# A change to a kernel

A Trainium2 kernel in raw Bass. Each change is traced through the code before it is run; then its result is given, and at the end why.

## The inputs

From the reference program:

~~~python
D_MODEL = 1024
BATCH = 1
SEQ = 1024
DEPTH = 1
CHUNK = 64
S5_WIDTH = 512
S5_GROUP = 16
S5_GROUPS = S5_WIDTH // S5_GROUP
S5_STATE = 64
CONV_WIDTH = 512
CONV_K = 3
ATTN_HEADS = 8
HEAD_DIM = 64
ATTN_WIDTH = ATTN_HEADS * HEAD_DIM
Q_BLOCK = 128
N_BRANCH = 3
MIX_WIDTH = S5_WIDTH + CONV_WIDTH + ATTN_WIDTH
D_FF = 4 * D_MODEL
IN_WIDTH = S5_WIDTH + 3 * CONV_WIDTH + 3 * ATTN_WIDTH + ATTN_HEADS + N_BRANCH * D_MODEL
EPS = 1e-6
NEG_INF = -1e30
ATTN_HEADS_PER_GROUP = 8
DILATED_GROUPS = ((128, 1), (512, 4), (2048, 16))
N_DIL = len(DILATED_GROUPS)
ATTN_WIDTH_2 = ATTN_HEADS_PER_GROUP * HEAD_DIM
ROPE_DIM = HEAD_DIM // 4
ROPE_THETA = 500000.0
BLK = 128
SGU_CHUNK = 128
SGU_GROUPS = 8
SGU_WIDTH = D_MODEL // 2
SGU_GROUP_DIM = SGU_WIDTH // SGU_GROUPS
D_FF_2 = -(-8 * D_MODEL // (3 * 256)) * 256
QKV_COLS = 3 * N_DIL * ATTN_WIDTH_2
IN_COLS = QKV_COLS + 2 * SGU_WIDTH + 2 * D_MODEL
_drawn_inputs = setup_inputs
def setup_inputs(seed=0):
    out = dict(first_inputs(seed))
    for name, value in second_inputs(seed + 1).items():
        if name != "x":
            out[name + "_2"] = value
    return out
def setup_inputs(seed=0):
    import zlib
    import numpy as np
    out = dict(_drawn_inputs(seed))
    spreads = {}
    factors = {'b_gate': 8.0,
     's5_a_re': 64.0,
     's5_a_im': 112.008,
     's5_log_dt': 111.328,
     's5_b_re': 200.0,
     's5_b_im': 200.0,
     's5_c_re': 200.0,
     's5_c_im': 200.0,
     'norm1_g_2': 8.0,
     'sgu_ln_g_2': 61.824,
     'sgu_ln_b_2': 57.939,
     'b_spatial_2': 2.683,
     'norm2_g_2': 25.042,
     'final_g_2': 23.98}
    for name, (base, spread) in spreads.items():
        noise = np.random.default_rng([zlib.crc32(name.encode()), seed]).standard_normal(out[name].shape)
        drawn = base * np.exp(spread * noise) if base else spread * noise
        out[name] = __import__('jax').numpy.asarray(drawn.astype(out[name].dtype))
    for name, factor in factors.items():
        out[name] = (out[name] * factor).astype(out[name].dtype)
    return out
~~~

## The kernel

This version passes the check below. Parts that the changes do not touch are left out, as marked.

~~~python
from contextlib import ExitStack
import concourse.bass as bass
from concourse import mybir
F32 = mybir.dt.float32
F32R = mybir.dt.float32r
I32 = mybir.dt.int32
ALU = mybir.AluOpType
ACT = mybir.ActivationFunctionType
AX = mybir.AxisListType.X
P = 128
L = 1024
D = 1024
KT = D // P
HALF = 512
EPS = 1e-6
# ... lines 16 to 19 left out
DFF = 4 * D
O_U, O_X, O_B, O_C = 0, 512, 1024, 1536
O_Q, O_K, O_V, O_F, O_G = 2048, 2560, 3072, 3584, 3592
DFF2 = 2816
NDIL = 3
O2_QKV, O2_U, O2_V, O2_GA, O2_GB = 0, 4608, 5120, 5632, 6656
SC, NC = 8, 128
GB = 8
V_NORM = 0
V_BG = 7 * KT
# ... lines 30 to 46 left out
    def __init__(self, sem):
        self.sem, self.n = sem, 0
    def take(self, n):
        base = self.n
        self.n += n
        return base
def hybrid_kernel(nc, A, out, upto=99):
    ctx = ExitStack()
    with ctx:
        def sb(name, shape, dt=F32, at=ctx):
            return at.enter_context(nc.sbuf_tensor(name, shape, dt))
        def sig(name):
            return Signal(ctx.enter_context(nc.semaphore(name)))
        ps = ctx.enter_context(nc.psum_tensor("ps", [P, 8, HALF], F32))
        scratch = {n: nc.dram_tensor(n, s, F32).ap() for n, s in (
            ("x_keep", [P, KT, L]), ("y_keep", [3, P, 4, L]), ("dil_keep", [NDIL, L, HEADS, HD + 2]))}
# ... lines 63 to 67 left out
        ones = cst[:, 4 * P:5 * P]
# ... lines 69 to 74 left out
        rstd = sb("rstd", [P, L])
        bf = sb("bf", [P, 1])
        raw = [sb(f"raw{j}", [P, UNIT]) for j in range(2)]
# ... lines 78 to 83 stand in the diff
            at = ExitStack()
            made = [sb(n, s, d, at) for n, s, d in items]
            at.close()
            return made
# ... lines 88 to 106 left out
        at_big = ExitStack()
        big = sb("big", [P, KT, L], F32, at_big)
# ... lines 109 to 117 stand in the diff
        at_big.close()
        (COSR, SINR, Q2, K2, V2, rt, rp, PB2, PT2, OS, mx2) = phase([
# ... lines 120 to 134 left out
        s_hi, s_lo, s_begun = sig("unit_hi_ready"), sig("unit_lo_ready"), sig("unit_begun")
        pe_a, pe_b = sig("pe_tile_a"), sig("pe_tile_b")
        dve_a, dve_b, act_a, act_b = sig("dve_took_a"), sig("dve_took_b"), sig("act_took_a"), sig("act_took_b")
        dv, ac, po, pe_s = sig("dve_step"), sig("act_step"), sig("pool_step"), sig("pe_step")
        d_in, d_in2 = sig("loaded"), sig("loaded_more")
        d_out, d_out_pool = sig("stored"), sig("stored_by_gpsimd")
        d_const, d_vec = sig("constants_loaded"), sig("vectors_loaded")
        def unit_no(c, i=None, per=2):
            return c, i, per
        def upto_unit(u, off):
            c, i, per = u
            return c + off if i is None else per * i + (c + off)
        def load_unit(sp, u, src, shape):
            c, i, per = u
            if c >= 2:
# ... lines 150 to 158 stand in the diff
            if c >= 2:
                act.wait_ge(s_begun.sem, upto_unit(u, 0))
            nc.scalar.activation(whi[c % 2][:, :], raw[c % 2][:, :], ACT.Copy).then_inc(s_hi.sem, 1)
        def split_lo(pool, u):
            c, i, per = u
            if c >= N_UNITS and i is None:
                return
            pool.wait_ge(s_hi.sem, upto_unit(u, 1))
            nc.gpsimd.tensor_tensor(wlo[c % 2][:, :], raw[c % 2][:, :], whi[c % 2][:, :].bitcast(F32),
                                    ALU.subtract).then_inc(s_lo.sem, 1)
# ... lines 169 to 176 left out
        def unit_view(c, ks):
            cols = 1024 if ks == 4 else UNIT
            hi_lo = [w[c % 2][:, 0:cols].rearrange("p (k n) -> p k n", k=ks) for w in (whi, wlo)]
            return lambda a, k, lo, n: hi_lo[a][:, k, lo:lo + n]
        def feature_tiles(pe, u, ks, src, bank, waits, ready):
            w = unit_view(u[0], ks)
            pe.wait_ge(s_lo.sem, upto_unit(u, 1))
            for n in range(4):
                m, half = n // 2, n % 2
                for s, v in waits(n):
# ... lines 187 to 192 stand in the diff
            def __init__(self):
# ... lines 194 to 208 stand in the diff
            return b
        class LoadX(Stage):
            def __init__(self):
                super().__init__()
                self.a, self.da = pe_a.take(16), dve_a.take(16)
                self.i = (d_in.take(64), d_in2.take(64))
            def act(self, e):
                for t in range(8):
                    if t >= 2:
                        e.wait_ge(pe_a.sem, self.a + 2 * (t - 1))
                    e.dma_start(sq[:, t % 2, :], A["x"][0, t * P:(t + 1) * P, :]).then_inc((d_in, d_in2)[t % 2].sem, 16)
# ... lines 220 to 232 left out
            def dve(self, e):
                for n in range(16):
                    t, q = n // 2, n % 2
                    e.wait_ge(pe_a.sem, self.a + n + 1)
                    nc.vector.tensor_copy(big[:, 4 * q:4 * q + 4, t * P:(t + 1) * P],
                                          ps[:, n % 4, :].rearrange("p (k t) -> p k t", k=4)).then_inc(dve_a.sem, 1)
        class Vectors(Stage):
            def __init__(self):
                super().__init__()
                self.p, self.d = pe_s.take(1), dv.take(1)
            def pe(self, e):
                self.begin(e)
                e.wait_ge(d_vec.sem, 16 * 10)
                nc.tensor.transpose(ps[:, 4, 0:V_N], ht[0:V_N, 0, 0:P], ident[0:V_N, 0:V_N]).then_inc(pe_s.sem, 1)
            def dve(self, e):
# ... lines 248 to 348 stand in the diff
                d_out.take(16)
            def act(self, e):
# ... lines 351 to 369 stand in the diff
                                                   in1=rstd[:, :], op0=ALU.mult, op1=ALU.mult).then_inc(dv.sem, 1)
                for n in range(16):
                    e.wait_ge(pe_a.sem, self.a + n + 1)
# ... lines 373 to 379 stand in the diff
                    t, q = n // 2, n % 2
                    if n >= 4:
                        e.wait_ge(dve_a.sem, self.da + n - 3)
                    for j in range(4):
                        last = nc.tensor.transpose(ps[:, n % 4, j * P:(j + 1) * P],
# ... lines 385 to 429 stand in the diff
            def __init__(self, w_in, gate_col, w_branch, bias):
                super().__init__()
                self.w_in, self.gate_col, self.wb, self.bias = w_in, gate_col, w_branch, bias
                nb = self.nb = len(w_branch)
                self.u = take_units(8 * nb)
                self.a, self.b = pe_a.take(16 * nb), pe_b.take(16 * nb)
# ... lines 436 to 443 stand in the diff
                return 8 * i + (self.d[b] + (n - 3 if b == 1 else 2 * n - 6))
# ... lines 445 to 450 left out
            def act(self, e):
                self.begin(e)
                for b in range(self.nb):
# ... lines 454 to 465 stand in the diff
                            nc.scalar.activation(bcur[:, :], vecs[:, bass.ds(2 * i + (self.bias + 8 * b), 2)],
                                                 ACT.Copy).then_inc(ac.sem, 1)
                        split_hi(e, unit_no(self.u + 8 * b + 1, i))
                        for n in range(4):
                            if n == 0 and self.bias is not None:
                                e.wait_ge(ac.sem, i + (self.ac + self.per * b + 5))
# ... lines 472 to 475 left out
                            else:
                                nc.scalar.activation(
                                    gate[:, n, :], ps[:, n, :], ACT.Sigmoid,
# ... lines 479 to 496 stand in the diff
                            e.wait_ge(act_a.sem, 4 * i + (self.aa + 16 * b + n + 1))
                            e.wait_ge(pe_b.sem, 4 * i + (self.b + 16 * b + n + 1))
# ... lines 499 to 501 left out
                            else:
                                nc.vector.tensor_tensor(gate[:, n, :], gate[:, n, :], ps[:, 4 + n, :],
                                                        ALU.mult).then_inc(dv.sem, 1)
# ... lines 505 to 521 stand in the diff
                self.u = take_units(n * (self.g + 1))
# ... lines 523 to 528 stand in the diff
                return [unit_no(first + j, i, per) for j in range(self.g + 1)]
            def slots(self, e, ups, down):
# ... lines 531 to 533 left out
                with e.Fori(0, pairs) as i:
                    for c in range(2):
                        us = self.units_of(c, i)
# ... lines 537 to 546 left out
            def at(base, step, c, i):
                return base + step * c if i is None else 2 * step * i + (base + step * c)
            def sp(self, e):
                def col(c, i):
                    return 256 * c if i is None else e.snap(512 * i + 256 * c)
                def ups(c, i, us):
                    for w, u in zip(self.ups, us):
                        load_unit(e, u, w[:, bass.ds(col(c, i), 256)].rearrange("(k p) n -> p k n", p=P), (KT, 256))
# ... lines 555 to 560 stand in the diff
                    split_hi(e, (us[0][0] + 1,) + us[0][1:])
                    for n in range(4):
                        if not (i is None and c == 0):
                            e.wait_ge(dv.sem, self.at(self.d, 8, c - 1, i) + (2 * n + 1))
                        e.wait_ge(pe_a.sem, self.at(self.a, 4 * self.g, c, i) + (n + 1))
                        nc.scalar.activation(fr[:, n, :], ps[:, n, :], ACT.Relu if self.g == 1 else ACT.Silu
                                             ).then_inc(act_a.sem, 1)
                    if self.g == 2:
                        split_hi(e, (us[1][0] + 1,) + us[1][1:])
                def down(c, i, u):
# ... lines 571 to 580 stand in the diff
                        e.wait_ge(dv.sem, self.at(self.d, 8, c, i) + (2 * n + 2))
                        nc.gpsimd.tensor_tensor(f_lo[:, c % 2, n // 2, (n % 2) * HALF:(n % 2 + 1) * HALF],
                                                fv[:, n % 2, :],
                                                f_hi[:, c % 2, n // 2, (n % 2) * HALF:(n % 2 + 1) * HALF].bitcast(F32),
                                                ALU.subtract).then_inc(po.sem, 1)
                def down(c, i, u):
                    split_lo(e, (u[0] + 1,) + u[1:])
                self.slots(e, ups, down)
            def dve(self, e):
# ... lines 590 to 604 left out
                def down(c, i, u):
                    for t in range(16):
                        m, half = t // 2, t % 2
                        e.wait_ge(pe_b.sem, self.at(self.b, 16, c, i) + (t + 1))
                        e.wait_ge(dve_b.sem, self.at(self.db, 16, c, i) + (t - 15))
                        dst = big[:, m, half * HALF:(half + 1) * HALF]
# ... lines 611 to 624 stand in the diff
                    w = unit_view(u[0], 2)
                    e.wait_ge(s_lo.sem, upto_unit(u, 1))
                    e.wait_ge(po.sem, self.at(self.o, 4, c, i) + 5)
                    for t in range(16):
                        m, half = t // 2, t % 2
                        e.wait_ge(dve_b.sem, self.at(self.db, 16, c, i) + (t - 3))
# ... lines 631 to 642 left out
            def __init__(self):
                super().__init__()
                self.u = take_units(2)
                self.a, self.aa = pe_a.take(16), act_a.take(16)
                self.out = d_out.take(64)
# ... lines 648 to 722 left out
                    e.dma_start(scratch["y_keep"][0, :, f, :], YA[:, :]).then_inc(d_out.sem, 16)
# ... lines 724 to 966 left out
            def __init__(self):
                super().__init__()
                self.u = take_units(6)
                self.a, self.aa = pe_a.take(24), act_a.take(8)
                self.d = dv.take(1 + 2 * 14)
                self.out = d_out.take(16)
# ... lines 973 to 989 left out
                e.dma_start(scratch["y_keep"][1], cacc[:, :, :]).then_inc(d_out.sem, 16)
            def pool(self, e):
                for k in range(6):
                    split_lo(e, unit_no(self.u + k + 1))
# ... lines 994 to 1028 left out
            def __init__(self):
                super().__init__()
                self.u = take_units(1)
                self.a, self.d, self.c = pe_a.take(2), dv.take(6), ac.take(3)
# ... lines 1033 to 1044 left out
            def pool(self, e):
                split_lo(e, unit_no(self.u + 1))
# ... lines 1047 to 1102 left out
                    e.dma_start(scratch["y_keep"][2], Yc[:, :, :]).then_inc(d_out.sem, 16)
            def pool(self, e):
                for k in range(3):
                    split_lo(e, unit_no(self.u + k + 1))
# ... lines 1107 to 1203 left out
        class Rope(Stage):
            def __init__(self):
                super().__init__()
                self.i, self.d, self.c = d_in.take(16), dv.take(10), ac.take(3)
# ... lines 1208 to 1215 left out
            def dve(self, e):
# ... lines 1217 to 1231 left out
                step(nc.vector.tensor_scalar(ang, ang, 3.1415925, -3.1415925, ALU.min, ALU.max))
                e.wait_ge(ac.sem, self.c + 2)
                step(nc.vector.tensor_scalar(ang2, ang2, -1.0, 1.5707963267948966, ALU.mult, ALU.add))
                step(nc.vector.tensor_scalar(SINR[:, :], SINR[:, :], c_rsgn, None, ALU.mult))
        class Dilated(Stage):
            def __init__(self, g, hg):
                super().__init__()
                self.g, self.hg, self.dil = g, hg, (1, 4, 8)[g]
                self.prev = [(b > 0, b % 2 == 1, False)[g] for b in range(8)]
                self.u = take_units(3)
                self.a, self.da = pe_a.take(16 + 8), dve_a.take(16 + 8)
# ... lines 1243 to 1245 left out
            def sp(self, e):
                for k in range(3):
                    c = O2_QKV + 1536 * k + 512 * self.g + 256 * self.hg
                    load_unit(e, unit_no(self.u + k), w_cols(A["w_in_2"][0], 0, c, KT, 256), (KT, 256))
            def act(self, e):
                self.begin(e)
                for k in range(3):
                    split_hi(e, unit_no(self.u + k + 1))
                for b in range(8):
                    lo = 0 if self.prev[b] else P
                    e.wait_ge(dve_a.sem, self.da + 16 + b + 1)
                    if b >= 2:
                        e.wait_ge(pe_b.sem, self.b + b - 1)
                    for h in range(4):
                        last = nc.scalar.activation(
# ... lines 1261 to 1264 left out
            def pool(self, e):
                for k in range(3):
                    split_lo(e, unit_no(self.u + k + 1))
                dst = scratch["dil_keep"][self.g][:, 4 * self.hg:4 * self.hg + 4, :]
                for b in range(8):
                    e.wait_ge(dv.sem, self.d + 32 + b + 1)
                    s, st = ((b * P, 1), (b // 2 + 4 * P * (b % 2), 4), (b, 8))[self.g]
                    e.dma_start(dst[s:s + st * (P - 1) + 1:st], OS[:, b, :, :]).then_inc(d_out_pool.sem, 16)
            def dve(self, e):
                self.begin(e)
                dil = self.dil
                for k, X in enumerate((Q2, K2)):
                    for n in range(4):
                        j, half = n // 2, n % 2
# ... lines 1279 to 1311 left out
                for b in range(8):
# ... lines 1313 to 1324 left out
                    e.wait_ge(pe_s.sem, self.p + b + 1)
                    nc.vector.tensor_copy(OS[:, b, :, 0:HD], ps[:, 6 + b % 2, 0:256].rearrange("p (h n) -> p h n", h=4)
                                          ).then_inc(dv.sem, 1)
            def pe(self, e):
                self.begin(e)
                for k in range(2):
                    feature_tiles(e, unit_no(self.u + k), KT, H, 0,
                                  lambda n: [(dve_a, self.da + 4 * (k - 1) + n + 1)] if k else [], pe_a)
                u = unit_no(self.u + 2)
                w = unit_view(u[0], KT)
                e.wait_ge(s_lo.sem, upto_unit(u, 1))
# ... lines 1336 to 1382 left out
            def __init__(self):
                super().__init__()
                self.i = (d_in.take(64), d_in2.take(64))
                self.d, self.c = dv.take(8 * 16), ac.take(8)
                self.a, self.da = pe_a.take(8), dve_a.take(8)
                d_out.take(16)
# ... lines 1389 to 1398 left out
                e.dma_start(scratch["y_keep"][0], Yd[:, :, :]).then_inc(d_out.sem, 16)
# ... lines 1400 to 1483 left out
                e.dma_start(scratch["y_keep"][1], gu[:, :, :]).then_inc(d_out.sem, 16)
            def pool(self, e):
                for k in range(4):
                    split_lo(e, unit_no(self.u + k + 1))
# ... lines 1488 to 1547 left out
        w_branch = A["w_branch"][0]
        stages = []
        def add(stage, stores=True):
            if isinstance(stage, S5):
                stage.close()
# ... lines 1553 to 1558 stand in the diff
        add(Norm(V_NORM))
        add(S5())
        add(Conv())
# ... lines 1562 to 1587 stand in the diff
        def _(sp):
            sp.dma_start(cst[:, :], A["constants"]).then_inc(d_const.sem, 16)
# ... lines 1590 to 1655 left out
~~~

## The check

Each version is built for the chip and then run in the instruction-level simulator with its race detector on. The run must end, and the outputs must be finite and agree with the reference within bounds. A version can fail by a data race, a semaphore race, a deadlock, NaN or inf, wrong values, a read of memory that it has not written, or a refusal by the build. The simulator fills memory that was never written with NaN and refuses most reads of bytes that still belong to an earlier tile. The race detector takes semaphore waits and drains, with what follows from them, as order. Queue order serves between TensorE's matmuls and transposes, except in the row-tile case below; on another engine it does not order a compute instruction's write after an earlier compute instruction's read, whatever the distance. It also counts as data races, when nothing orders them, two engines on one PSUM bank and 32-partition quadrant, reads included; two matmuls from different row tiles of one tiling mode into one bank and quadrant; and two Pool instructions in which different Q7 cores both read or both write the same 16 partitions, the cores being counted from each operand's start partition. A wait on an engine's compute instruction covers its earlier compute instructions. Most reads of SBUF or PSUM bytes last written under another tensor's name are refused, padding included.

## Change 1, to the kernel above

~~~diff
--- before.py
+++ after.py
@@ -78,6 +78,8 @@
         whi = [sb(f"whi{j}", [P, UNIT], F32R) for j in range(2)]
         wlo = [sb(f"wlo{j}", [P, UNIT], F32R) for j in range(2)]
         h_hi = sb("h_hi", [P, KT, L], F32R)
+        with ExitStack() as at_low:
+            xh = sb("xh", [P, KT, L], F32, at_low)
         h_lo = sb("h_lo", [P, KT, L], F32R)
         H = (h_hi, h_lo)
         def phase(items):
@@ -109,9 +111,8 @@
         (y_hi, y_lo, yt, gate, bcur) = phase([
             ("y_hi", [P, 4, L], F32R), ("y_lo", [P, 4, L], F32R),
             ("yt", [P, 2, L], F32), ("gate", [P, 4, HALF], F32), ("bcur", [P, 2], F32)])
-        (xr, sq, ssp, ht) = phase([
-            ("xr", [P, KT, L], F32), ("sq", [P, 2, L], F32),
-            ("ssp", [P, L], F32), ("ht", [P, 2, L], F32)])
+        (xr, sq, ht) = phase([
+            ("xr", [P, KT, L], F32), ("sq", [P, 3, L], F32), ("ht", [P, 2, L], F32)])
         (f_hi, f_lo, fr, fv) = phase([
             ("f_hi", [P, 2, 2, L], F32R), ("f_lo", [P, 2, 2, L], F32R),
             ("fr", [P, 4, HALF], F32), ("fv", [P, 2, HALF], F32)])
@@ -150,9 +151,9 @@
                 sp.wait_ge(s_lo.sem, upto_unit(u, -1))
             k, n = shape
             sp.dma_start(raw[c % 2][:, 0:k * n].rearrange("p (k n) -> p k n", k=k), src).then_inc(ld[c % 2].sem, 16)
-        def split_hi(act, u):
+        def split_hi(act, u, early=False):
             c, i, per = u
-            if c >= N_UNITS and i is None:
+            if i is None and (c >= N_UNITS or (c in early_units and not early)):
                 return
             half = 16 * (c // 2 + 1)
             act.wait_ge(ld[c % 2].sem, half if i is None else 8 * per * i + half)
@@ -187,6 +188,24 @@
                     pe.wait_ge(s.sem, v)
                 mm3(ps[:, bank + n, :], lambda a, k: w(a, k, m * P, P),
                     lambda b, k: src[b][:, k, half * HALF:(half + 1) * HALF], ks, n == 0).then_inc(ready.sem, 1)
+        def first_tiles(pe, u, src, waits, ready, kwait):
+            w = unit_view(u[0], KT)
+            pe.wait_ge(s_lo.sem, upto_unit(u, 1))
+            for n in range(4):
+                for s, v in waits(n):
+                    pe.wait_ge(s.sem, v)
+            for k in range(KT):
+                kwait(k)
+                for n in range(4):
+                    m, half = n // 2, n % 2
+                    for q, (a, b) in enumerate(((0, 0), (0, 1), (1, 0))):
+                        last = nc.tensor.matmul(ps[:, n, :], w(a, k, m * P, P),
+                                                src[b][:, k, half * HALF:(half + 1) * HALF],
+                                                start=(k == 0 and q == 0), stop=(k == KT - 1 and q == 2))
+                        if k == 0 and n == 0 and q == 0:
+                            last.then_inc(s_begun.sem, 1)
+                    if k == KT - 1:
+                        last.then_inc(ready.sem, 1)
         compute_signals = [pe_a, pe_b, dve_a, dve_b, act_a, act_b, dv, ac, po, pe_s, d_in, d_in2]
         marks = [{}, {}]
         class Stage:
@@ -194,15 +213,16 @@
                 self.after = [(x, n) for x, n in marks[-1].items() if n and marks[-2].get(x, 0) != n]
             def close(self, stores=True):
                 marks.append({x: x.n for x in compute_signals + ([d_out, d_out_pool] if stores else [])})
-            def begin(self, e):
+            def begin(self, e, stores=True):
                 for x, n in self.after:
-                    e.wait_ge(x.sem, n)
+                    if stores or x not in (d_out, d_out_pool):
+                        e.wait_ge(x.sem, n)
             def sp(self, e): pass
             def act(self, e): pass
             def pool(self, e): pass
             def dve(self, e): pass
             def pe(self, e): pass
-        units = [0]
+        units, early_units = [0], []
         def take_units(n):
             b = units[0]
             units[0] += n
@@ -248,101 +268,104 @@
                 e.wait_ge(pe_s.sem, self.p + 1)
                 nc.vector.tensor_copy(vecs[:, :], ps[:, 4, 0:V_N]).then_inc(dv.sem, 1)
         class Rstd:
-            def __init__(self):
-                self.a, self.d, self.p = ac.take(9), dv.take(10), pe_s.take(1)
-            def act(self, e):
+            def __init__(self, bank):
+                self.bank = bank
+                self.a, self.d, self.p = ac.take(9), dv.take(2), pe_s.take(8)
+            def act(self, e, final):
                 for k in range(KT):
-                    if k >= 2:
-                        e.wait_ge(dv.sem, self.d + k - 1)
-                    nc.scalar.activation(sq[:, k % 2, :], big[:, k, :], ACT.Square).then_inc(ac.sem, 1)
-                e.wait_ge(dv.sem, self.d + 9)
+                    for x, n in final(k):
+                        e.wait_ge(x.sem, n)
+                    if k >= 3:
+                        e.wait_ge(pe_s.sem, self.p + k - 2)
+                    nc.scalar.activation(sq[:, k % 3, :], big[:, k, :], ACT.Square).then_inc(ac.sem, 1)
+                e.wait_ge(dv.sem, self.d + 1)
                 nc.scalar.activation(rstd[:, :], rstd[:, :], ACT.Sqrt).then_inc(ac.sem, 1)
             def dve(self, e):
+                e.wait_ge(pe_s.sem, self.p + 8)
+                nc.vector.tensor_scalar(rstd[:, :], ps[:, self.bank:self.bank + 2, :].rearrange("p a n -> p (a n)"),
+                                        1.0 / D, EPS, ALU.mult, ALU.add).then_inc(dv.sem, 1)
+                e.wait_ge(ac.sem, self.a + 9)
+                nc.vector.reciprocal(rstd[:, :], rstd[:, :]).then_inc(dv.sem, 1)
+                e.wait_ge(dv.sem, self.d + 2)
+            def pe(self, e):
                 for k in range(KT):
                     e.wait_ge(ac.sem, self.a + k + 1)
-                    if k == 0:
-                        nc.vector.tensor_copy(ssp[:, :], sq[:, 0, :]).then_inc(dv.sem, 1)
-                    else:
-                        e.wait_ge(dv.sem, self.d + k)
-                        nc.vector.tensor_tensor(ssp[:, :], ssp[:, :], sq[:, k % 2, :], ALU.add).then_inc(dv.sem, 1)
-                e.wait_ge(pe_s.sem, self.p + 1)
-                nc.vector.tensor_scalar(rstd[:, :], ps[:, 4:6, :].rearrange("p a n -> p (a n)"), 1.0 / D, EPS,
-                                        ALU.mult, ALU.add).then_inc(dv.sem, 1)
-                e.wait_ge(ac.sem, self.a + 9)
-                nc.vector.reciprocal(rstd[:, :], rstd[:, :]).then_inc(dv.sem, 1)
-                e.wait_ge(dv.sem, self.d + 10)
-            def pe(self, e):
-                e.wait_ge(dv.sem, self.d + 8)
-                for half in range(2):
-                    last = nc.tensor.matmul(ps[:, 4 + half, :], ones, ssp[:, half * HALF:(half + 1) * HALF],
-                                            start=True, stop=True)
-                last.then_inc(pe_s.sem, 1)
+                    for half in range(2):
+                        last = nc.tensor.matmul(ps[:, self.bank + half, :], ones,
+                                                sq[:, k % 3, half * HALF:(half + 1) * HALF],
+                                                start=k == 0, stop=k == KT - 1)
+                    last.then_inc(pe_s.sem, 1)
         def vec(row, k):
             return vecs[:, row + k:row + k + 1]
+        def after_a(k):
+            return max(2 * k, 1)
+        def after_b(k):
+            return min(2 * k + 3, 2 * KT)
+        def in_pairs(a, b):
+            for k in range(KT):
+                a(k)
+                if k:
+                    b(k - 1)
+            b(KT - 1)
         class Norm(Stage):
-            def __init__(self, row):
+            def __init__(self, row, post=None, x=None, x_in=None, final=None, bank=4, keep=False):
                 super().__init__()
-                self.row, self.r = row, Rstd()
-                self.a, self.d, self.o = ac.take(8), dv.take(8), po.take(8)
+                self.row, self.post, self.x, self.x_in, self.final, self.keep = row, post, x, x_in, final, keep
+                if post is not None:
+                    self.r0, self.d0 = Rstd(bank), dv.take(16)
+                self.r = Rstd(4)
+                self.a, self.d = ac.take(8), dv.take(16)
+                early_units.append(units[0] + 1)
+                self.next_unit = units[0]
+                if keep:
+                    d_out.take(16)
+            def ready(self, k):
+                return [(dv, self.d + after_b(k))]
             def act(self, e):
-                self.begin(e)
-                self.r.act(e)
+                if self.final is None:
+                    self.begin(e)
+                final = self.final or (lambda k: [])
+                if self.post is not None:
+                    self.r0.act(e, final)
+                    final = lambda k: [(dv, self.d0 + after_b(k))]
+                self.r.act(e, final)
+                if self.keep:
+                    e.dma_start(scratch["x_keep"], big[:, :, :]).then_inc(d_out.sem, 16)
                 for k in range(KT):
-                    e.wait_ge(dv.sem, self.d + k + 1)
+                    e.wait_ge(dv.sem, self.d + after_a(k))
                     nc.scalar.activation(h_hi[:, k, :], ht[:, k % 2, :], ACT.Copy).then_inc(ac.sem, 1)
+                    if k == 4:
+                        split_hi(e, unit_no(self.next_unit + 1), early=True)
             def dve(self, e):
-                self.begin(e)
+                if self.final is None:
+                    self.begin(e)
+                if self.post is not None:
+                    self.r0.dve(e)
+                    e.wait_ge(d_in.sem, self.x_in + 16)
+                    def scale(k):
+                        nc.vector.scalar_tensor_tensor(out=big[:, k, :], in0=big[:, k, :], scalar=vec(self.post, k),
+                                                       in1=rstd[:, :], op0=ALU.mult, op1=ALU.mult).then_inc(dv.sem, 1)
+                    def add_x(k):
+                        e.wait_ge(dv.sem, self.d0 + after_a(k))
+                        nc.vector.tensor_tensor(big[:, k, :], big[:, k, :], self.x[:, k, :], ALU.add).then_inc(dv.sem, 1)
+                    in_pairs(scale, add_x)
                 self.r.dve(e)
-                for k in range(KT):
+                def normed(k):
                     if k >= 2:
-                        e.wait_ge(po.sem, self.o + k - 1)
+                        e.wait_ge(dv.sem, self.d + after_b(k - 2))
                     nc.vector.scalar_tensor_tensor(out=ht[:, k % 2, :], in0=big[:, k, :], scalar=vec(self.row, k),
                                                    in1=rstd[:, :], op0=ALU.mult, op1=ALU.mult).then_inc(dv.sem, 1)
-            def pool(self, e):
-                self.begin(e)
-                for k in range(KT):
+                def low(k):
                     e.wait_ge(ac.sem, self.a + k + 1)
-                    nc.gpsimd.tensor_tensor(h_lo[:, k, :], ht[:, k % 2, :], h_hi[:, k, :].bitcast(F32),
-                                            ALU.subtract).then_inc(po.sem, 1)
+                    nc.vector.tensor_tensor(h_lo[:, k, :], ht[:, k % 2, :], h_hi[:, k, :].bitcast(F32),
+                                            ALU.subtract).then_inc(dv.sem, 1)
+                in_pairs(normed, low)
             def pe(self, e):
-                self.begin(e)
+                if self.final is None:
+                    self.begin(e)
+                if self.post is not None:
+                    self.r0.pe(e)
                 self.r.pe(e)
-        class Residual(Stage):
-            def __init__(self, row, keep=True):
-                super().__init__()
-                self.row, self.keep = row, keep
-                self.r = Rstd() if row is not None else None
-                self.d = dv.take(8 + (8 if self.r else 0))
-                self.i = d_in.take(16)
-                if keep:
-                    d_out.take(16)
-            def act(self, e):
-                self.begin(e)
-                e.dma_start(xr[:, :, :], scratch["x_keep"]).then_inc(d_in.sem, 16)
-                if self.r:
-                    self.r.act(e)
-                if self.keep:
-                    e.wait_ge(dv.sem, self.d + (16 if self.r else 8))
-                    e.wait_ge(d_in.sem, self.i + 16)
-                    e.dma_start(scratch["x_keep"], big[:, :, :]).then_inc(d_out.sem, 16)
-            def dve(self, e):
-                self.begin(e)
-                n = 0
-                if self.r:
-                    self.r.dve(e)
-                    for k in range(KT):
-                        nc.vector.scalar_tensor_tensor(out=big[:, k, :], in0=big[:, k, :], scalar=vec(self.row, k),
-                                                       in1=rstd[:, :], op0=ALU.mult, op1=ALU.mult).then_inc(dv.sem, 1)
-                    n = KT
-                e.wait_ge(d_in.sem, self.i + 16)
-                for k in range(KT):
-                    if n:
-                        e.wait_ge(dv.sem, self.d + k + 1)
-                    nc.vector.tensor_tensor(big[:, k, :], big[:, k, :], xr[:, k, :], ALU.add).then_inc(dv.sem, 1)
-            def pe(self, e):
-                self.begin(e)
-                if self.r:
-                    self.r.pe(e)
         class Store0(Stage):
             def __init__(self):
                 super().__init__()
@@ -351,19 +374,17 @@
                 self.begin(e)
                 e.dma_start(scratch["x_keep"], big[:, :, :]).then_inc(d_out.sem, 16)
         class Final(Stage):
-            def __init__(self):
+            def __init__(self, final):
                 super().__init__()
-                self.r = Rstd()
+                self.final, self.r = final, Rstd(0)
                 self.d, self.a, self.da = dv.take(8), pe_a.take(16), dve_a.take(16)
                 d_out.take(16 * 8)
             def act(self, e):
-                self.begin(e)
-                self.r.act(e)
+                self.r.act(e, self.final)
                 for t in range(8):
                     e.wait_ge(dve_a.sem, self.da + 2 * t + 2)
                     e.dma_start(out[0, t * P:(t + 1) * P, :], xr[:, t, :]).then_inc(d_out.sem, 16)
             def dve(self, e):
-                self.begin(e)
                 self.r.dve(e)
                 for k in range(KT):
                     nc.vector.scalar_tensor_tensor(out=big[:, k, :], in0=big[:, k, :], scalar=vec(V_NORM + 6 * KT, k),
@@ -373,7 +394,6 @@
                     nc.vector.tensor_copy(xr[:, n // 2, (n % 2) * HALF:(n % 2 + 1) * HALF],
                                           ps[:, n % 4, :]).then_inc(dve_a.sem, 1)
             def pe(self, e):
-                self.begin(e)
                 self.r.pe(e)
                 e.wait_ge(dv.sem, self.d + 8)
                 for n in range(16):
@@ -385,45 +405,53 @@
                                                    big[:, 4 * q + j, t * P:(t + 1) * P], ident)
                     last.then_inc(pe_a.sem, 1)
         class Out(Stage):
-            def __init__(self, w):
+            def __init__(self, w, merge, add_x):
                 super().__init__()
-                self.w = w
+                self.w, self.merge, self.add_x = w, merge, add_x
                 self.u, self.a, self.da = take_units(4), pe_a.take(16), dve_a.take(16)
-                self.ac, self.o = ac.take(8), po.take(8)
+                self.ac, self.d, self.x_in = ac.take(8), dv.take(8), d_in.take(16)
+            def final(self, k):
+                return [(dve_a, self.da + 2 * k + 2)]
             def sp(self, e):
                 for j in range(4):
                     load_unit(e, unit_no(self.u + j), w_cols(self.w, 0, 256 * j, KT, 256), (KT, 256))
             def act(self, e):
-                self.begin(e)
+                e.wait_ge(pe_a.sem, self.a)
                 for k in range(KT):
+                    e.wait_ge(dv.sem, self.merge.final(k))
                     nc.scalar.activation(h_hi[:, k, :], big[:, k, :], ACT.Copy).then_inc(ac.sem, 1)
+                e.wait_ge(pe_b.sem, self.merge.b + 16 * self.merge.nb)
+                e.dma_start(xr[:, :, :], scratch["x_keep"]).then_inc(d_in.sem, 16)
                 with e.Fori(0, 2) as i:
                     for j in range(2):
                         split_hi(e, unit_no(self.u + 1 + j, i))
             def pool(self, e):
-                self.begin(e)
-                for k in range(KT):
-                    e.wait_ge(ac.sem, self.ac + k + 1)
-                    nc.gpsimd.tensor_tensor(h_lo[:, k, :], big[:, k, :], h_hi[:, k, :].bitcast(F32),
-                                            ALU.subtract).then_inc(po.sem, 1)
                 with e.Fori(0, 2) as i:
                     for j in range(2):
                         split_lo(e, unit_no(self.u + 1 + j, i))
             def dve(self, e):
-                self.begin(e)
+                for k in range(KT):
+                    e.wait_ge(ac.sem, self.ac + k + 1)
+                    nc.vector.tensor_tensor(h_lo[:, k, :], big[:, k, :], h_hi[:, k, :].bitcast(F32),
+                                            ALU.subtract).then_inc(dv.sem, 1)
+                e.wait_ge(dv.sem, self.d + 8)
+                if self.add_x:
+                    e.wait_ge(d_in.sem, self.x_in + 16)
                 with e.Fori(0, 2) as i:
                     for n in range(8):
                         e.wait_ge(pe_a.sem, 8 * i + (self.a + n + 1))
-                        k = n // 2
-                        nc.vector.tensor_copy(big[:, bass.ds(4 * i + k, 1), (n % 2) * HALF:(n % 2 + 1) * HALF],
-                                              ps[:, n % 4, :].unsqueeze(1)).then_inc(dve_a.sem, 1)
+                        at = (slice(None), bass.ds(4 * i + n // 2, 1), slice((n % 2) * HALF, (n % 2 + 1) * HALF))
+                        if self.add_x:
+                            nc.vector.tensor_tensor(big[at], ps[:, n % 4, :].unsqueeze(1), xr[at], ALU.add
+                                                    ).then_inc(dve_a.sem, 1)
+                        else:
+                            nc.vector.tensor_copy(big[at], ps[:, n % 4, :].unsqueeze(1)).then_inc(dve_a.sem, 1)
             def pe(self, e):
-                self.begin(e)
-                e.wait_ge(po.sem, self.o + 8)
-                with e.Fori(0, 2) as i:
-                    for j in range(2):
-                        feature_tiles(e, unit_no(self.u + j, i), KT, H, 0,
-                                      lambda n: [(dve_a, 8 * i + (self.da + 4 * j + n - 3))], pe_a)
+                first_tiles(e, unit_no(self.u), H, lambda n: [], pe_a,
+                            lambda k: e.wait_ge(dv.sem, self.d + k + 1))
+                for j in range(1, 4):
+                    feature_tiles(e, unit_no(self.u + j), KT, H, 0,
+                                  lambda n: [(dve_a, self.da + 4 * j + n - 3)], pe_a)
         def w_cols(w, row0, col0, ks, n):
             return w[row0:row0 + ks * P, col0:col0 + n].rearrange("(k p) n -> p k n", p=P)
         class Merge(Stage):
@@ -436,8 +464,10 @@
                 self.aa = act_a.take(16 * nb)
                 self.d = [dv.take(16 if b == 0 else 32) for b in range(nb)]
                 self.per = 4 if bias is None else 8
-                self.ac, self.o = ac.take(self.per * nb), po.take(4 * nb)
+                self.ac, self.lo = ac.take(self.per * nb), dve_a.take(4 * nb)
                 self.i = (d_in.take(32 * nb), d_in2.take(32 * nb))
+            def final(self, k):
+                return self.d[-1] + 4 * (k + 1)
             def taken(self, b, i, n):
                 if b == 0:
                     return 4 * i + (self.d[0] + n - 3)
@@ -454,12 +484,15 @@
                     for k in range(4):
                         n = 4 * b + k
                         if n >= 2:
-                            e.wait_ge(po.sem, self.o + n - 1)
-                        if n >= 4 and k == 0:
+                            e.wait_ge(dve_a.sem, self.lo + n - 1)
+                        e.dma_start(yt[:, k % 2, :], scratch["y_keep"][b, :, k, :]).then_inc((d_in, d_in2)[k % 2].sem, 16)
+                        if k == 0:
+                            continue
+                        if k == 1 and b:
                             e.wait_ge(pe_b.sem, self.b + 16 * b)
-                        e.dma_start(yt[:, k % 2, :], scratch["y_keep"][b, :, k, :]).then_inc((d_in, d_in2)[k % 2].sem, 16)
-                        e.wait_ge((d_in, d_in2)[k % 2].sem, self.i[k % 2] + 16 * (n // 2 + 1))
-                        nc.scalar.activation(y_hi[:, k, :], yt[:, k % 2, :], ACT.Copy).then_inc(ac.sem, 1)
+                        for kk in (0, 1) if k == 1 else (k,):
+                            e.wait_ge((d_in, d_in2)[kk % 2].sem, self.i[kk % 2] + 16 * ((4 * b + kk) // 2 + 1))
+                            nc.scalar.activation(y_hi[:, kk, :], yt[:, kk % 2, :], ACT.Copy).then_inc(ac.sem, 1)
                     with e.Fori(0, 4) as i:
                         if self.bias is not None:
                             e.wait_ge(act_a.sem, 4 * i + (self.aa + 16 * b))
@@ -479,18 +512,17 @@
                                     bias=bcur[:, n // 2:n // 2 + 1]).then_inc(act_a.sem, 1)
                         split_hi(e, unit_no(self.u + 8 * b + 2, i))
             def pool(self, e):
-                self.begin(e)
                 for b in range(self.nb):
-                    for k in range(4):
-                        e.wait_ge(ac.sem, self.ac + self.per * b + k + 1)
-                        nc.gpsimd.tensor_tensor(y_lo[:, k, :], yt[:, k % 2, :], y_hi[:, k, :].bitcast(F32),
-                                                ALU.subtract).then_inc(po.sem, 1)
                     with e.Fori(0, 4) as i:
                         split_lo(e, unit_no(self.u + 8 * b + 1, i))
                         split_lo(e, unit_no(self.u + 8 * b + 2, i))
             def dve(self, e):
                 self.begin(e)
                 for b in range(self.nb):
+                    for k in range(4):
+                        e.wait_ge(ac.sem, self.ac + self.per * b + k + 1)
+                        nc.vector.tensor_tensor(y_lo[:, k, :], yt[:, k % 2, :], y_hi[:, k, :].bitcast(F32),
+                                                ALU.subtract).then_inc(dve_a.sem, 1)
                     with e.Fori(0, 4) as i:
                         for n in range(4):
                             dst = big[:, bass.ds(2 * i + n // 2, 1), (n % 2) * HALF:(n % 2 + 1) * HALF]
@@ -505,17 +537,19 @@
                                 e.wait_ge(dv.sem, 8 * i + (self.d[b] + 2 * n + 1))
                                 nc.vector.tensor_tensor(dst, dst, gate[:, n, :].unsqueeze(1), ALU.add).then_inc(dv.sem, 1)
             def pe(self, e):
-                self.begin(e)
+                self.begin(e, stores=False)
                 for b in range(self.nb):
-                    e.wait_ge(po.sem, self.o + 4 * b + 4)
                     with e.Fori(0, 4) as i:
                         feature_tiles(e, unit_no(self.u + 8 * b, i), KT, H, 0,
                                       lambda n: [(act_a, 4 * i + (self.aa + 16 * b + n - 3))], pe_a)
+                        e.wait_ge(dve_a.sem, self.lo + 4 * b + 4)
                         feature_tiles(e, unit_no(self.u + 8 * b + 1, i), 4, (y_hi, y_lo), 4,
                                       lambda n: [(dv, self.taken(b, i, n))], pe_b)
         class FeedForward(Stage):
-            def __init__(self, ups, down, width):
+            def __init__(self, ups, down, width, norm, onto_x, load_x=False):
                 super().__init__()
+                self.norm, self.onto_x, self.stored = norm, onto_x, d_out.n
+                self.x_in = d_in.take(16) if load_x else None
                 self.ups, self.down, self.n = ups, down, width // 256
                 self.g = len(ups)
                 n = self.n
@@ -523,6 +557,8 @@
                 self.a, self.b = pe_a.take(4 * self.g * n), pe_b.take(16 * n)
                 self.aa, self.db, self.d = act_a.take(4 * n), dve_b.take(16 * n), dv.take(8 * n)
                 self.o = po.take(4 * n + 1)
+            def final(self, k):
+                return [(po, self.o + 4 * self.n + 1), (dve_b, self.db + 16 * (self.n - 1) + 2 * k + 2)]
             def units_of(self, c, i):
                 per = 2 * (self.g + 1)
                 first = self.u + self.g + (self.g + 1) * c
@@ -555,6 +591,10 @@
                 def down(c, i, u):
                     load_unit(e, u, self.down[bass.ds(col(c, i), 256), :].rearrange("(k p) n -> p k n", p=P), (2, D))
                 self.slots(e, ups, down)
+                if self.x_in is not None:
+                    e.wait_ge(d_out.sem, self.stored)
+                    e.wait_ge(pe_a.sem, self.a + 4 * self.g * self.n)
+                    e.dma_start(xh[:, :, :], scratch["x_keep"]).then_inc(d_in.sem, 16)
             def act(self, e):
                 self.begin(e)
                 def ups(c, i, us):
@@ -571,10 +611,16 @@
                     split_hi(e, (u[0] + 1,) + u[1:])
                 self.slots(e, ups, down)
             def pool(self, e):
-                self.begin(e)
-                nc.gpsimd.memset(big[:, :, :], 0.0).then_inc(po.sem, 1)
+                split_lo(e, unit_no(self.u + 1))
+                self.begin(e)
+                if self.onto_x:
+                    nc.gpsimd.memset(fv[:, 0, 0:1], 0.0).then_inc(po.sem, 1)
+                else:
+                    e.wait_ge(d_out.sem, self.stored)
+                    nc.gpsimd.memset(big[:, :, :], 0.0).then_inc(po.sem, 1)
                 def ups(c, i, us):
-                    split_lo(e, (us[0][0] + 1,) + us[0][1:])
+                    if not (c == 0 and i is None):
+                        split_lo(e, (us[0][0] + 1,) + us[0][1:])
                     if self.g == 2:
                         split_lo(e, (us[1][0] + 1,) + us[1][1:])
                     for n in range(4):
@@ -611,14 +657,17 @@
                         nc.vector.tensor_tensor(dst, dst, ps[:, 4 + t % 4, :], ALU.add).then_inc(dve_b.sem, 1)
                 self.slots(e, ups, down)
             def pe(self, e):
-                self.begin(e)
                 def ups(c, i, us):
                     first = i is None and c == 0
-                    if self.g == 1:
+                    if first:
+                        first_tiles(e, us[0], H, lambda n: [], pe_a,
+                                    lambda k: [e.wait_ge(x.sem, n) for x, n in self.norm.ready(k)])
+                    elif self.g == 1:
                         feature_tiles(e, us[0], KT, H, 0, lambda n: [(act_a, self.at(self.aa, 4, c, i) + (n - 3))], pe_a)
                     else:
                         feature_tiles(e, us[0], KT, H, 0,
-                                      lambda n: [] if first else [(dv, self.at(self.d, 8, c, i) + (2 * n - 7))], pe_a)
+                                      lambda n: [(dv, self.at(self.d, 8, c, i) + (2 * n - 7))], pe_a)
+                    if self.g == 2:
                         feature_tiles(e, us[1], KT, H, 0,
                                       lambda n: [(act_a, self.at(self.aa, 4, c, i) + (n + 1))], pe_a)
                 def down(c, i, u):
@@ -1553,6 +1602,7 @@
             else:
                 stage.close(stores)
             stages.append(stage)
+            return stage
         add(LoadX())
         add(Vectors())
         add(Store0(), False)
@@ -1562,26 +1612,23 @@
         add(Decay())
         for hg in range(2):
             add(Attention(hg))
-        add(Merge(A["w_in"][0], [O_G + D * b for b in range(3)], [w_branch[512 * b:512 * b + 512] for b in range(3)], V_BG))
-        add(Out(A["w_out"][0]))
-        add(Residual(V_NORM + KT), False)
-        add(Norm(V_NORM + 2 * KT))
-        add(FeedForward([A["w_ff1"][0]], A["w_ff2"][0], DFF))
-        add(Residual(V_NORM + 3 * KT), False)
-        add(Norm(V_NORM + 4 * KT))
+        merge = add(Merge(A["w_in"][0], [O_G + D * b for b in range(3)],
+                          [w_branch[512 * b:512 * b + 512] for b in range(3)], V_BG))
+        mixed = add(Out(A["w_out"][0], merge, add_x=False))
+        norm = add(Norm(V_NORM + 2 * KT, post=V_NORM + KT, x=xr, x_in=mixed.x_in, final=mixed.final, keep=True), False)
+        ff = add(FeedForward([A["w_ff1"][0]], A["w_ff2"][0], DFF, norm, onto_x=False, load_x=True))
+        add(Norm(V_NORM + 4 * KT, post=V_NORM + 3 * KT, x=xh, x_in=ff.x_in, final=ff.final, bank=0, keep=True))
         add(Rope())
         for g in range(NDIL):
             for hg in range(2):
                 add(Dilated(g, hg))
         add(Combine())
         add(Spatial())
-        add(Merge(A["w_in_2"][0], [O2_GA, O2_GB], [A["w_proj_attn_2"][0], A["w_proj_sgu_2"][0]], None))
-        add(Out(A["w_out_2"][0]))
-        add(Residual(None), False)
-        add(Norm(V_NORM + 5 * KT))
-        add(FeedForward([A["w_ffn_gate_2"][0], A["w_ffn_up_2"][0]], A["w_ffn_down_2"][0], DFF2))
-        add(Residual(None, keep=False))
-        add(Final())
+        merge = add(Merge(A["w_in_2"][0], [O2_GA, O2_GB], [A["w_proj_attn_2"][0], A["w_proj_sgu_2"][0]], None))
+        mixed = add(Out(A["w_out_2"][0], merge, add_x=True))
+        norm = add(Norm(V_NORM + 5 * KT, final=mixed.final))
+        ff = add(FeedForward([A["w_ffn_gate_2"][0], A["w_ffn_up_2"][0]], A["w_ffn_down_2"][0], DFF2, norm, onto_x=True))
+        add(Final(ff.final))
         N_UNITS = units[0]
         block = ctx.enter_context(nc.Block())
         @block.sync
~~~

### Trace

1. The hunks, in order.
- `xh` [P,KT,L] is created in a stack that closes at once, so `h_lo` takes its bytes.
- `ssp` goes; `sq` grows to 3 rows.
- `split_hi` gains `early` and skips units in `early_units`.
- `first_tiles` is added: banks 0-3, k outermost, one `s_begun` increment.
- `begin` gains `stores`.
- `Rstd` sums in PSUM at `bank`: `ac` 9, `dv` 2, `pe_s` 8.
- `Norm` absorbs the post norm, the residual and the x store. Its low part moves to DVE, and an early split stands at k == 4.
- `Residual` goes. `Final` loses its begins.
- `Out` loses its begins, loads `xr`, and may add x while evacuating.
- `Merge`: `y_lo` moves to DVE and is counted on `dve_a`.
- `FeedForward`: `xh` load, early `split_lo`, conditional memset, `first_tiles` with `norm.ready`.
- The stage list is rebuilt.

2. Space of the phase. Before: `xr` 32 KiB + `sq` 8 + `ssp` 4 + `ht` 8 = 52 KiB. After: 32 + 12 + 8 = 52 KiB. `xh` shares with `h_lo` and adds nothing. Closed.

3. Counts of `in_pairs`. The order is a0, a1, b0, a2, b1, ..., a7, b6, b7. a0 ends at 1, a1 at 2, a2 at 4 and a7 at 14, as `max(2 * k, 1)` says. b0 ends at 3, b3 at 9, b6 at 15 and b7 at 16, as `min(2 * k + 3, 2 * KT)` says. Both `dv.take(16)` match, and `Rstd` makes two DVE increments. Closed.

4. `Rstd` buffers. ACT writes `sq[k % 3]` at k=3 after `pe_s >= p+1`, which covers the matmuls that read slot 0. At k=7 it needs p+5, the reader of slot 1 at k=4. Between r0 and r, ACT waits on `dv >= d0 + 3`, which follows DVE's `pe_s >= p+8`. All slots are then free. Two groups are open, in banks 4 and 5 or in 0 and 1, one per bank, so `start` clears no neighbour's bits. Closed.

5. Does a `Rstd(0)` collide with the down matmuls? Those use banks 4-7 (`ps[:, 4 + t % 4, :]`). ACT's squares wait for `po >= o + 4n + 1`. Pool's last step there follows `dv`, hence the activations that read banks 0-3. For the same reason `sq` rows over `fr` and `fv` are free. The final wait `db + 16(n-1) + 2k + 2` names both halves of row k: 2 for k=0, 16 for k=7. Closed.

6. `xh` over `h_lo`. SP loads it after `pe_a >= a + 4*g*n`, when every up matmul has read `h_lo`, and after `d_out >= stored`, when x is in DRAM. DVE reads it after `d_in >= x_in+16`. `low(0)` writes `h_lo` after `ac >= a+1`. ACT reached that copy only after waiting for `dv >= d0+16`, the last `add_x`. Order and names hold.

7. `Out`. `merge.final(k)` is d+4(k+1). Trip i=0 with n=1 ends at 4, and i=3 with n=3 ends at 32, so row k is complete. ACT overwrites `h_hi` after `pe_a >= self.a`, the last gate matmul. The `xr` DMA over `y_hi` and `y_lo` waits for all `pe_b`. DVE's overwriting of `big` follows `ac` for all eight rows and its own `dv >= d+8`. Closed.

8. The early split, with its convention. Unit c is zero-based: `split_lo` needs `s_hi >= c+1`, and the tiles need `s_lo >= c+1`. The split needs
`if c >= 2: act.wait_ge(s_begun.sem, upto_unit(u, 0))`, that is `s_begun >= c`. One increment comes per unit at its first matmul, as `first_tiles` shows. So splitting unit c needs unit c-1 to have begun, which makes sense: `whi[c % 2]` held unit c-2. `Norm` calls it with c = `next_unit + 1`, so ACT waits at k == 4 until PE has begun unit `next_unit`, the first unit of the next stage that takes units.

9. First `Norm(V_NORM)`. No listed earlier stage takes a unit by its printed constructor, and the next one with units is S5. With `next_unit` 0, c is 1, below 2, and no `s_begun` wait applies. Closed.

10. The `Norm` before the first FeedForward. `FeedForward.pe` has no begin now. `first_tiles` waits for unit u's `s_lo`, split by the stage before, then for `norm.ready(0)`, `dv >= d+3`. That is `low(0)`, which needs only `ac >= a+1`. PE therefore starts unit u while ACT is at k=1 or later, and ACT's wait after copy 4 is met. The same holds for the `Norm` before the second FeedForward. Closed for both.

11. The `Norm(V_NORM + 4 * KT, post=..., x=xh, ...)` is followed by `add(Rope())` and then `Dilated(0, 0)`. Rope takes no units in its constructor, so `next_unit` is U, the first unit of Dilated, far above 2. After copy k=4, ACT waits for `s_begun >= U+1`. Units 0 to U-1 give only U. Is anything able to begin unit U before ACT goes on?

12. `Dilated.pe` opens with `self.begin(e)` and only then calls `feature_tiles(e, unit_no(self.u + k), ...)`. Its `after` list is what Rope changed: Rope's constructor takes `dv.take(10)` and `ac.take(3)`, so the list holds Rope's totals of `dv` and `ac`. The `stores` argument drops only `d_out` signals and is not given here.

13. Can those totals arrive with ACT stopped? This `Norm` has `self.a` = `ac.take(8)`, and ACT has made 5 of the 8. The last 3 come from copies k=5,6,7, after the blocked wait, and Rope's total lies 3 higher still. `dv` is stuck too: `low(5)` waits for `ac >= a+6`. DVE cannot finish the Norm, so it does not reach Rope. Rope's left-out body cannot help, since its target includes the Norm's missing increments.

14. The cycle is: ACT in Norm waits for `s_begun >= U+1`; PE in `Dilated.begin` waits for `ac`; `ac` is ACT's step counter and its remaining increments stand behind ACT's wait. PE takes its queue in program order, and no other printed PE code can begin unit U sooner. Every schedule meets this.

15. Remaining places. `Merge` counts four `dve_a` per branch, and PE waits `lo + 4b + 4` before the tiles that read `y_lo`; DVE makes them before its Fori. At k == 1 ACT converts rows 0 and 1 after `pe_b` of the prior branch, and the DMA to `yt` waits for the DVE reader two back. The `Final` transposes follow `dv >= d+8`. None of these fails earlier.

16. Weighing. Aliasing, banks and counters close on the printed waits. One fault is certain: the early split suits a Norm whose consumer starts PE per row, and unit 1 at the start, but not the Norm before Rope and Dilated, whose PE begins behind the full stage barrier. The forecast is a deadlock among ACT, PE and DVE at k == 4 of that Norm.

Verdict before the run: it deadlocks (chance of passing: 4 in 100).

### Result

The version deadlocked.

~~~text
DeadlockException: Deadlock detected!
simulate(): machine quiescent with 16 timeline(s) still parked — deadlock:
  core 0 I-13443: parked on SemWait { wait: SyncWait { sync_type: semaphore, id: 111, ant_name: Some("dve_step"), wait_mode: sem_ge_imm, wait_value: Some(480), wait_reg: None }, receive_overhead_ns: 12 }
  core 0 I-1428: parked on SemWait { wait: SyncWait { sync_type: semaphore, id: 104, ant_name: Some("unit_begun"), wait_mode: sem_ge_imm, wait_value: Some(76), wait_reg: None }, receive_overhead_ns: 8 }
  core 0 I-208: parked on SemWait { wait: SyncWait { sync_type: semaphore, id: 103, ant_name: Some("unit_lo_ready"), wait_mode: sem_ge_imm, wait_value: Some(77), wait_reg: None }, receive_overhead_ns: 0 }
  core 0 I-2579: parked on SemWait { wait: SyncWait { sync_type: semaphore, id: 102, ant_name: Some("unit_hi_ready"), wait_mode: sem_ge_imm, wait_value: Some(77), wait_reg: None }, receive_overhead_ns: 35 }
  core 0 I-5666: parked on SemWait { wait: SyncWait { sync_type: semaphore, id: 112, ant_name: Some("act_step"), wait_mode: sem_ge_imm, wait_value: Some(166), wait_reg: None }, receive_overhead_ns: 7 }
[cut]
~~~

## Trying a fix

Steps 11 to 14 found this fault: `unit_begun` 76 is ACT's early split of unit U+1, so U = 75; `act_step` 166 is likely DVE's `low(5)` and `dve_step` 480 PE's `Dilated.begin`. The early split must leave this Norm only. The message is cut.

~~~diff
--- before.py
+++ after.py
@@ -316,5 +316,7 @@
                 self.r = Rstd(4)
                 self.a, self.d = ac.take(8), dv.take(16)
-                early_units.append(units[0] + 1)
+                self.early = x is not xh
+                if self.early:
+                    early_units.append(units[0] + 1)
                 self.next_unit = units[0]
                 if keep:
@@ -335,5 +337,5 @@
                     e.wait_ge(dv.sem, self.d + after_a(k))
                     nc.scalar.activation(h_hi[:, k, :], ht[:, k % 2, :], ACT.Copy).then_inc(ac.sem, 1)
-                    if k == 4:
+                    if self.early and k == 4:
                         split_hi(e, unit_no(self.next_unit + 1), early=True)
             def dve(self, e):
@@ -615,5 +617,5 @@
                 self.begin(e)
                 if self.onto_x:
-                    nc.gpsimd.memset(fv[:, 0, 0:1], 0.0).then_inc(po.sem, 1)
+                    nc.gpsimd.memset(ht[:, 0, 0:1], 0.0).then_inc(po.sem, 1)
                 else:
                     e.wait_ge(d_out.sem, self.stored)
~~~

Only the Norm before Rope takes `xh`, so only it loses the early split; unit U+1 is then not listed as early, and `Dilated.act` splits it once, after PE can begin U. Counts stay. A hidden race is also closed: nothing printed orders DVE's likely first write of `fv` after the placeholder memset, whereas `ht` is idle there and `begin` covers its readers. The second block's unrun merges, `Out` and `Final` remain the risk. Chance of passing: 77 in 100.

The patched version passed the check.

The pass confirms that the cycle is gone and that the second block runs to its end; a chip run was not made. The patch cures the fault and gives up one early split. "must leave this Norm only" is too strong: a row-wise start in `Dilated.pe`, as in `FeedForward.pe`, would serve too. The `ht` hunk guesses at left-out DVE lines; no run tested it alone, so the `fv` race is not proven.

## Why change 1 failed

The rule comes from the code: a `wait_ge` whose increments stand behind it in the cycle is never met. Before the change, `Dilated.act` made this split after its own `begin`, with every copy of the Norm already made. The splits before both FeedForwards were protected by their `first_tiles`, and the one before S5 by `if c >= 2`. A chip running these waits would hang too; not run there.

The trace in hindsight. Steps 11 to 14 decided it.
- Step 12 is incomplete in "the list holds Rope's totals of `dv` and `ac`": both are listed, but Rope also has `d_in.take(16)`, so `d_in` is listed too.
- Step 14 is false in "PE in `Dilated.begin` waits for `ac`" as the place where PE stops: `compute_signals` puts `dv` before `ac`, so PE meets the unmet `dv` total first. The cycle holds, since `dv` waits on `ac` through `low(5)`.

Step 13 set Rope's left-out body aside by its totals and did not rest on it. The failing run stopped before the later uses of what steps 3, 4, 5, 7 and 15 describe; the patched version ran through them and passed.

To carry over. When a stage issues a wait early for the next consumer's first matmul, check for every instance which stage takes the next units, and whether anything that TensorE waits for before that matmul needs, directly or through another engine, a step that stands behind the early wait.
